# A change to a kernel

A Trainium2 kernel in Tile. Each change is traced through the code before it is run; then its result is given, and at the end why.

## The inputs

From the reference program:

~~~python
D_MODEL = 1024
BATCH = 1
SEQ = 2048
DEPTH = 1
DEC_BATCH = 1
DEC_SEQ = 64
PAST_LEN = 512
CHUNK = 64
D_A = D_MODEL
D_B = D_MODEL
D_MIX = D_A + D_B
CONV_A_W = 3
CONV_B_W = 4
SSM_HEADDIM = 64
SSM_HEADS = D_B // SSM_HEADDIM
SSM_GROUPS = 4
D_STATE = 128
D_XBC = D_B + 2 * SSM_GROUPS * D_STATE
SPLITS = [D_A, D_A, D_A, D_A, D_B, D_XBC, SSM_HEADS]
D_IN_PROJ = sum(SPLITS)
EPS = 1e-5
kernel_name = "hybrid_shortconv_ssd_stream_step"
_first_inputs = setup_inputs
_narrow_inputs = setup_inputs
~~~

The reference program's inputs, by name, type and shape:

~~~text
x_prompt: float32 [1, 2048, 1024]
x_sample: float32 [1, 64, 1024]
state_conv_a: float32 [1, 1, 2, 1024]
state_conv_b: float32 [1, 1, 3, 2048]
state_ssm: float32 [1, 1, 16, 64, 128]
c_prompt: float32 [1, 1024]
c_sample: float32 [1, 1024]
w_mod: float32 [1, 1024, 3072]
b_mod: float32 [1, 3072]
norm_in_w: float32 [1, 1024]
w_in: float32 [1, 1024, 7184]
conv_a_w: float32 [1, 3, 1024]
norm_a_w: float32 [1, 1024]
conv_b_w: float32 [1, 4, 2048]
conv_b_b: float32 [1, 2048]
dt_bias: float32 [1, 16]
a_log: float32 [1, 16]
d_skip: float32 [1, 16]
norm_b_w: float32 [1, 1024]
w_out: float32 [1, 2048, 1024]
norm_f_w: float32 [1024]
~~~

## The kernel

This version passes the check below. Parts that the changes do not touch are left out, as marked.

~~~python
from collections import deque
from contextlib import ExitStack
import concourse.bass as bass
import concourse.tile as tile
from concourse import mybir
from concourse._compat import with_exitstack
F32 = mybir.dt.float32
F32R = mybir.dt.float32r
AF = mybir.ActivationFunctionType
ALU = mybir.AluOpType
D = 1024
NP_TOK = 2048
NS_TOK = 64
NTOK = NP_TOK + NS_TOK
KT = D // 128
NCH = 17
NH = 16
EPS = 1e-5
PASS = ((0, 512, ((0, 512),)), (1024, 544, ((0, 272), (272, 272))))
PRODS = ("A11", "S1", "S2", "S4", "S3", "A12", "A22")
COL_B, COL_C, COL_H, COL_G, COL_Z, COL_X, COL_DT = 0, 1024, 2048, 3072, 4096, 5120, 7168
@with_exitstack
def kernel_body(
    ctx: ExitStack,
# ... lines 25 to 29 left out
):
    nc = tc.nc
    PE, ACT, DVE, POOL, SP = nc.tensor, nc.scalar, nc.vector, nc.gpsimd, nc.sync
# ... lines 33 to 37 left out
    def pool(stack, name, bufs=1, **kw):
        return stack.enter_context(tc.tile_pool(name=name, bufs=bufs, **kw))
# ... lines 40 to 55 left out
    scol = const.tile([128, KT, 2], F32, tag="scol", name="scol")
    bcol = const.tile([128, KT, 2], F32, tag="bcol", name="bcol")
# ... lines 58 to 65 left out
    stats = pool(ctx, "stats", bufs=4)
# ... lines 67 to 76 left out
    def rsqrt_mean(ss, n, out):
        ms = stats.tile([128, 1], F32, tag="ms", name="ms")
        DVE.tensor_scalar(out=ms[:n], in0=ss, scalar1=1.0 / D, scalar2=EPS, op0=ALU.mult, op1=ALU.add)
        POOL.tensor_tensor(out=out, in0=ms[:n], in1=mhalf[:n], op=ALU.pow)
    wo = {}
    def phase_project():
        stack = ExitStack()
        psum = pool(stack, "ps1", bufs=1, space=bass.MemoryType.PSUM, reuse_waits="tile")
        hstack = ExitStack()
        ring = [4, 5, 6, 7]
        def bank(no=None):
            if no is None:
                no = ring.pop(0)
                ring.append(no)
            return psum.tile([128, 512], F32, tag=f"bank{no}", name=f"bank{no}")
        for no in range(8):
            bank(no)
        lp = pool(stack, "lp", bufs=1, reuse_waits="tile")
        hs1 = pool(hstack, "hs1", bufs=1, side="right", reuse_waits="tile")
        carry_b = lp.tile([128, 16, 3], F32, tag="carry_b", name="carry_b")
        carry_a = lp.tile([128, 8, 2], F32, tag="carry_a", name="carry_a")
        wdt = lp.tile([128, 12, 48], F32R, tag="wdt", name="wdt")
        bg, later, now = deque(), deque(), [0]
        def push(cost, fn, tags=(), ready=0):
            bg.append((ready, cost, frozenset(tags), fn))
        def after(fn, tags=(), wait=1):
            later.append((now[0] + wait, frozenset(tags), fn))
        def run_later():
            for _ in range(len(later)):
                item = later.popleft()
                if item[0] <= now[0]:
                    item[2]()
                else:
                    later.append(item)
        def run_bg(credit):
            while bg and credit > 0 and bg[0][0] <= now[0]:
                item = bg.popleft()
                item[3]()
                credit -= item[1]
            return credit
        def flush(tag=None):
            def mine(tags):
                return tag is None or tag in tags
            while True:
                hit = [x for x in later if mine(x[1])]
                if hit:
                    later.remove(hit[0])
                    hit[0][2]()
                elif any(mine(x[2]) for x in bg):
# ... lines 126 to 144 stand in the diff
        raws = [hs1.tile([128, KT, 256], F32, tag=f"raw{i}", name=f"raw{i}") for i in range(2)]
        def load_rows(chunks, rows):
            out = []
            for i, (c, r) in enumerate(zip(chunks, rows)):
                t = row(r, [128, D], "xt")
                n = 128 if c < 16 else 64
                SP.dma_start(out=t[:n], in_=x_prompt[c * 128:c * 128 + 128, :] if c < 16 else x_sample)
                out.append((i * 128, n, t))
            return out
        def x_sums(xs, ss, i0=0, i1=4):
            for i, (off, n, t) in list(enumerate(xs))[i0:i1]:
                for h in range(2):
                    junk = lp.tile([128, 544], F32, tag="junk", name="junk")
                    ACT.activation(out=junk[:n, 0:512], in_=t[:n, h * 512:(h + 1) * 512], func=AF.Square,
                                   accum_out=ss[:n, i, h:h + 1])
        def x_ss():
            return stats.tile([128, 4, 2], F32, tag="ss", name="ss", bufs=2)
        def x_scale(xs, ss):
            w, n = len(xs), xs[0][1]
            ms = stats.tile([128, 4], F32, tag="ms4", name="ms4", bufs=2)
            DVE.tensor_tensor(out=ms[:n, 0:w], in0=ss[:n, 0:w, 0], in1=ss[:n, 0:w, 1], op=ALU.add)
            DVE.tensor_scalar(out=ms[:n, 0:w], in0=ms[:n, 0:w], scalar1=1.0 / D, scalar2=EPS, op0=ALU.mult, op1=ALU.add)
            POOL.tensor_tensor(out=ms[:n, 0:w], in0=ms[:n, 0:w], in1=mhalf[:n].to_broadcast([n, w]), op=ALU.pow)
            for i, (off, m, t) in enumerate(xs):
                DVE.tensor_scalar(out=t[:m], in0=t[:m], scalar1=ms[:m, i:i + 1], scalar2=None, op0=ALU.mult)
        def turn_x(xs, k):
            pt = bank()
            for off, n, t in xs:
                PE.transpose(pt[:, off:off + n], t[:n, k * 128:(k + 1) * 128], ident[:n, :n])
            return pt
        SRC = ((0, 0), (0, 1), (0, 0), (1, 1), None, (1, 0), (1, 0))
        wstate = {}
        def w_load(g):
            if g >= len(work):
                return
            raw = raws[g % 2] = hs1.tile([128, KT, 256], F32, tag=f"raw{g % 2}", name="raw")
            col = work[g][0]
            SP.dma_start(out=raw, in_=w_in[:, col:col + 256].rearrange("(k p) f -> p k f", p=128))
            wstate[g] = {"raw": raw, "w": {}}
        def quarter(raw, i, j):
            return raw[:, 4 * i:4 * i + 4, 128 * j:128 * j + 128]
        def sub(out, a, b):
            DVE.tensor_tensor(out=out, in0=a, in1=b, op=ALU.subtract)
        def w_src(g, j):
            st = wstate[g]
            return st["t3"] if SRC[j] is None else quarter(st["raw"], *SRC[j])
        def w_hi(g, j):
            w = lp.tile([128, 2, 4, 128], F32R, tag=f"w{j}", name=f"w{j}")
            wstate[g]["w"][j] = w
            ACT.copy(out=w[:, 0], in_=w_src(g, j))
        def w_lo(g, j):
            w = wstate[g]["w"][j]
            sub(w[:, 1], w_src(g, j), w[:, 0].bitcast(F32))
            st = wstate[g]
            raw = st["raw"]
            b11, b12, b21, b22 = (quarter(raw, *ij) for ij in ((0, 0), (0, 1), (1, 0), (1, 1)))
            if j == 0:
                st["t3"] = lp.tile([128, 4, 128], F32, tag="t3", name="t3")
                sub(st["t3"], b22, b12)
                sub(b12, b12, b11)
            elif j == 1:
                sub(b11, b22, b12)
            elif j == 5:
                sub(b21, b21, b11)
# ... lines 209 to 214 left out
        def product(p, g, s):
            q = PRODS[s]
            w = wstate[g]["w"][s]
            hi, lo = hq[q]
            for u, (o, n) in enumerate(PASS[p][2]):
                ps = banks[u][{0: "x", 1: "y", 2: "x", 3: "y", 4: "x", 5: "z", 6: "x"}[s]]
                for k in range(4):
                    for i, (a, h) in enumerate(((0, hi), (0, lo), (1, hi))):
                        PE.matmul(ps[:, 0:n], w[:, a, k, :], h[:, k, o:o + n],
                                  start=(s in (0, 1, 5) and k == 0 and i == 0), stop=(k == 3 and i == 2), skip_group_check=True)
        banks = {}
        def open_banks(p, g, s):
            for u in range(len(PASS[p][2])):
                b = banks.setdefault(u, {})
                if s == 0:
                    b["x"] = bank(g % 2 if p == 0 else u)
                elif s == 1:
                    b["y"] = bank(2 if p == 0 else 2 + u)
                elif s == 5:
                    b["z"] = bank(3 if p == 0 else 2 + u)
        keep = {}
        def evac(p, g, s):
            half = PASS[p][1]
            kind = work[g][1]
            if s < 3:
                keep[s] = lp.tile([128, 544], F32, tag=f"keep{s}", name=f"keep{s}")
            for u, (o, n) in enumerate(PASS[p][2]):
                b = banks[u]
                if s < 3:
                    ACT.copy(out=keep[s][:, o:o + n], in_=b["y" if s == 1 else "x"][:, 0:n])
                    continue
                f, ps, other, o2 = {3: (1, "y", 2, o), 4: (1, "x", 1, half + o), 5: (0, "z", 0, o), 6: (0, "x", None, half + o)}[s]
                r = kind["rows"][f]
                for col, m0, m in segs(o2, n, kind["base"], kind["gap"]):
                    if other is None:
                        ACT.copy(out=r[:, col:col + m], in_=b[ps][:, m0:m0 + m])
                    else:
                        DVE.tensor_tensor(out=r[:, col:col + m], in0=b[ps][:, m0:m0 + m],
                                          in1=keep[other][:, o + m0:o + m0 + m], op=ALU.add)
        def spill(dst, t, p, gap):
            c0 = 8 * p
            SP.dma_start(out=dst(c0, c0 + 8, 128), in_=t[:, 0:1024].rearrange("p (c t) -> p c t", t=128))
            if p:
                SP.dma_start(out=dst(16, 17, 64), in_=t[:, 1024 + gap:1088 + gap].rearrange("p (c t) -> p c t", t=64))
        def z_pair(t0):
            kind = {"base": 0, "gap": 0}
            def begin(p):
                kind["rows"] = [row(f, [128, 1088], "z_row") for f in range(2)]
            def done(p, f):
                t, n, r = t0 + f, 2 * PASS[p][1], kind["rows"][f]
                def dst(c0, c1, m):
# ... lines 266 to 272 left out
        def x_pair(t0):
            kind = {"base": 3, "gap": 3}
            def begin(p):
# ... lines 276 to 284 left out
            def done(p, f):
                t, r = t0 + f, kind["rows"][f]
                n = 1091 if p else 1024
                if t < 8:
                    half, slot = t // 4, t % 4
                else:
                    g = (t - 8) % 4
                    half, slot = g // 2, (4 if t < 12 else 6) + g % 2
                def dst(c0, c1, m):
# ... lines 294 to 296 left out
                def first():
# ... lines 298 to 301 left out
                    else:
                        st = stash[:, 0:96].rearrange("p (q s t) -> p q s t", q=2, s=3)
# ... lines 304 to 320 left out
        def a_pairs(t0):
# ... lines 322 to 334 left out
            def h_done(p, f):
# ... lines 336 to 341 left out
                def tap(k):
                    if k == 0:
# ... lines 344 to 346 left out
                        else:
                            st = stash[:, 96:128].rearrange("p (q s t) -> p q s t", q=2, s=2)
# ... lines 349 to 356 left out
            def gb_begin(kind, name):
                def begin(p):
# ... lines 359 to 372 left out
            def dst(f):
# ... lines 374 to 401 left out
        def dt_parts():
# ... lines 403 to 406 left out
            def load():
                held["raw"] = raw = lp.tile([128, 12, NH], F32, tag="dt_raw", name="dt_raw")
                SP.dma_start(out=raw[:, 0:8, :], in_=w_in[:, COL_DT:COL_DT + NH].rearrange("(k p) f -> p k f", p=128))
                POOL.memset(wdt[:, :, 32:48].bitcast(F32), 0.0)
                held["bias"] = stats.tile([128, NH], F32, tag="dtb", name="dtb", bufs=1)
# ... lines 412 to 414 left out
            def split_dt():
                raw = held["raw"]
# ... lines 417 to 419 left out
            def project_dt(p, r):
                half = PASS[p][1]
                dtT = held["dtT"] = row(r, [32, 1088], "dtT")
                for h2, (qa, qb, kb0) in enumerate((("A11", "A12", 4), ("S1", "A22", 8))):
                    for o, n in PASS[p][2]:
                        ps = bank()
                        for i, (q, k0) in enumerate(((qa, 0), (qb, kb0))):
                            hi, lo = hq[q]
# ... lines 428 to 431 left out
            def gather(p):
                dtT, bias = held["dtT"], held["bias"]
# ... lines 434 to 496 left out
        def gate_load(k, r):
            raw = row(r, [128, D], "raw_gate")
            SP.dma_start(out=raw, in_=w_mod.rearrange("(p k) n -> p k n", k=KT)[:, k, 2 * D:3 * D])
            gate_held[k] = raw
        def gate_part(k):
            raw = gate_held.pop(k)
            if k == 0:
                gate_held["no"] = ring.pop(0)
                gate_held["ps"] = bank(gate_held["no"])
            ps = gate_held["ps"]
            for j in range(4):
                PE.matmul(ps[32 * j:32 * j + 2, 0:256], cvec[:, :, k], raw[:, j * 256:(j + 1) * 256],
                          start=(k == 0), stop=(k == KT - 1))
            if k == KT - 1:
                gb = row(4, [128, 256], "gb")
                for j in range(4):
                    q, col = slice(32 * j, 32 * j + 2), slice(j * 256, (j + 1) * 256)
                    SP.dma_start(out=gb[q, 0:256], in_=b_mod[:, 2 * D + j * 256:2 * D + (j + 1) * 256]
                                 .partition_broadcast(2).rearrange("p o n -> p (o n)"))
                    DVE.tensor_tensor(out=gb[q, 0:256], in0=ps[q, 0:256], in1=gb[q, 0:256], op=ALU.add)
                    SP.dma_start(out=g_d[:, col], in_=gb[q, 0:256])
                ring.append(gate_held["no"])
        def load_state():
            it = gate_held["state"] = row(4, [128, 8, 128], "ssm_in")
            SP.dma_start(out=it, in_=state_ssm[0, 0].rearrange("(t e) q n -> (e q) t n", e=2))
        def turn_state():
            it = gate_held["state"]
            ot = row(5, [128, 8, 128], "ssm_t")
            for hf in range(2):
                pt = bank()
                for j in range(4):
                    PE.transpose(pt[:, j * 128:(j + 1) * 128], it[:, 4 * hf + j, :], ident)
                DVE.tensor_copy(out=ot[:, 4 * hf:4 * hf + 4, :], in_=pt.rearrange("p (j t) -> p j t", t=128))
            SP.dma_start(out=s0_d, in_=ot.rearrange("p j t -> p (j t)"))
        def sample_parts():
            c, n, held = 16, NS_TOK, {}
            sq = stats.tile([128, 2, NS_TOK], F32, tag="sqs", name="sqs", bufs=1)
            def load(hf):
                v = [row(2 + i, [128, 1024], f"smp{i}") for i in range(4)]
                xb = held["xb"] = v[0][:, 0:512].rearrange("p (s t) -> p s t", t=n)
                rb = held["rb"] = v[0][:, 512:1024].rearrange("p (h t) -> p h t", t=n)
                st = held["st"] = v[1][:, 0:512]
# ... lines 539 to 546 left out
                SP.dma_start(out=st, in_=s0_d[:, hf * 512:(hf + 1) * 512])
# ... lines 548 to 552 left out
            def decay(hf):
# ... lines 554 to 558 left out
                for h in range(8):
                    ACT.activation(out=rb[:n, h, :], in_=rb[:n, h, :], func=AF.Relu, scale=-1.0,
                                   bias=acum[:n, c, 8 * hf + h:8 * hf + h + 1])
                ACT.activation(out=rb[:n], in_=rb[:n], func=AF.Exp, scale=-1.0)
            def ssd1(hf):
                xb, lt, bc, xd, xe = (held[k] for k in ("xb", "rb", "bc", "xd", "xe"))
                h0 = 8 * hf
                px, pb = bank(), bank()
                px4 = px.rearrange("p (s t) -> p s t", t=128)
                pb4 = pb.rearrange("p (s t) -> p s t", t=128)
                for g in range(2):
                    PE.matmul(pb4[:n, 2 + g, 0:n], xb[:, 4 + g, :], xb[:, 6 + g, :], start=True, stop=True)
                for g in range(2):
                    PE.transpose(pb4[:n, g, :], xb[:, 4 + g, :], ident)
                for j in range(4):
                    PE.transpose(px4[:n, j, :], xb[:, j, :], ident)
                ACT.copy(out=bc[:n, 0:2, :], in_=pb4[:n, 0:2, :])
# ... lines 576 to 584 left out
            def ssd2(hf):
                xb, lt, bc, xd, xe, st = (held[k] for k in ("xb", "rb", "bc", "xd", "xe", "st"))
                py, po, ps = held["p"] = bank(), bank(), bank()
                py4, po4 = (t.rearrange("p (s t) -> p s t", t=128) for t in (py, po))
                for j in range(4):
                    for e in range(2):
                        PE.matmul(py4[64 * e:64 * e + 64, j, 0:n], xd[:n, 2 * j + e, :], lt[:n, 2 * j + e, :],
                                  start=True, stop=True)
                for j in range(4):
                    PE.matmul(po4[:, j, 0:n], st[:, j * 128:(j + 1) * 128], xb[:, 6 + j // 2, :], start=True, stop=True)
                for g in range(2):
                    PE.matmul(ps[:, g * 256:(g + 1) * 256], bc[:n, g, :],
                              xe[:n, 4 * g:4 * g + 4, :].rearrange("p h q -> p (h q)"), start=True, stop=True)
            def join(hf):
                xb, et, zt, st = (held[k] for k in ("xb", "et", "zt", "st"))
# ... lines 600 to 602 left out
                for j in range(4):
                    DVE.scalar_tensor_tensor(out=xb[:, j, :], in0=xb[:, j, :], scalar=dcol[:, 4 * hf + j:4 * hf + j + 1],
                                             in1=py4[:, j, 0:n], op0=ALU.mult, op1=ALU.add)
                DVE.tensor_tensor(out=et, in0=po4[:, :, 0:n], in1=et, op=ALU.mult)
                DVE.tensor_tensor(out=y, in0=y, in1=et, op=ALU.add)
                DVE.tensor_tensor(out=zt, in0=y, in1=zt, op=ALU.mult)
                DVE.tensor_tensor(out=st.rearrange("p (h q) -> p h q", q=64), in0=st.rearrange("p (h q) -> p h q", q=64),
                                  in1=cdec[:, c, h0:h0 + 8].unsqueeze(2).to_broadcast([128, 8, 64]), op=ALU.mult)
                DVE.tensor_tensor(out=st, in0=ps, in1=st, op=ALU.add)
                SP.dma_start(out=vb_d[:, 4 * hf:4 * hf + 4, :], in_=zt)
                ACT.activation(out=et, in_=zt, func=AF.Square)
                DVE.tensor_reduce(out=sq[:, hf, :], in_=et.rearrange("p s t -> p t s"), axis=mybir.AxisListType.X, op=ALU.add)
            def store(hf):
                pt = bank()
                for j in range(4):
                    PE.transpose(pt[:, j * 128:(j + 1) * 128], held["st"][:, j * 128:(j + 1) * 128], ident)
                ACT.copy(out=held["ot"], in_=pt)
                SP.dma_start(out=ssm_s[0, 0].rearrange("(t e) q n -> (e q) t n", e=2)[:, 4 * hf:4 * hf + 4, :],
                             in_=held["ot"].rearrange("p (j t) -> p j t", t=128))
                if hf:
                    pr = bank()
                    for i in range(2):
                        PE.matmul(pr[:n, 0:1], sq[:, i, :], ones[:, 0:1], start=(i == 0), stop=(i == 1))
                    rsqrt_mean(pr[:n, 0:1], n, rbs[:n])
            return load, decay, ssd1, ssd2, join, store
# ... lines 628 to 653 stand in the diff
        def sample_x():
            xin["s"] = load_rows([16], [2])
            xin["ss"] = x_ss()
            x_sums(xin["s"], xin["ss"])
        def sample_h():
            (off, n, t), = xin["s"]
            pt = bank()
            for k in range(KT):
                PE.transpose(pt[:, k * 64:(k + 1) * 64], t[:n, k * 128:(k + 1) * 128], ident[:n, :n])
            o = row(3, [128, KT, 64], "h_s")
            for k in range(KT):
                ACT.activation(out=o[:, k, :], in_=pt[:, k * 64:(k + 1) * 64], func=AF.Identity,
                               scale=scol[:, k, 1:2], bias=bcol[:, k, 1:2])
            store_h(o, 0, 1024, 64)
        hook(22, 5, sample_x)
        hook(23, 0, lambda: x_scale(xin["s"], xin["ss"]))
        hook(23, 2, sample_h)
        def group_load(gi):
            xin[gi] = load_rows(range(8 + 4 * gi, 12 + 4 * gi), range(2, 6))
            xin[gi, "ss"] = x_ss()
        def group_turn(gi, j):
            o = row(6 + j % 2, [128, 2, 512], "h_g")
            for i in range(2):
                k = 2 * j + i
                pt = turn_x(xin[gi], k)
                ACT.activation(out=o[:, i, :], in_=pt, func=AF.Identity, scale=scol[:, k, 0:1], bias=bcol[:, k, 0:1])
            store_h(o, 2 * j, 512 * gi, 512)
        for gi, (gl, gt) in enumerate(((24 * 7, 25 * 7), (25 * 7 + 4, 26 * 7 + 3))):
            hook(gl // 7, gl % 7, lambda gi=gi: group_load(gi))
            for i in range(2):
                hook((gt - 3 + i) // 7, (gt - 3 + i) % 7, lambda gi=gi, i=i: x_sums(xin[gi], xin[gi, "ss"], 2 * i, 2 * i + 2))
            hook((gt - 1) // 7, (gt - 1) % 7, lambda gi=gi: x_scale(xin[gi], xin[gi, "ss"]))
            for j in range(4):
                hook((gt + j) // 7, (gt + j) % 7, lambda gi=gi, j=j: group_turn(gi, j))
        def temp(r, name, k0, o):
            ts = []
            for i in range(2):
                t = row(r + i, [128, 2, 544], name)
                SP.dma_start(out=t, in_=hs_d[:, k0 + 2 * i:k0 + 2 * i + 2, o:o + 544])
                ts.append(t)
# ... lines 694 to 699 left out
        def put(q, ts):
            hi, lo = h_tile(q, 544)
            for i in range(2):
                split(ts[i], hi[:, 2 * i:2 * i + 2, :], lo[:, 2 * i:2 * i + 2, :])
        def second(s):
            a, b, c = tm["a"], tm["b"], tm.get("c")
            if s == 1:
                for i in range(2):
                    DVE.tensor_tensor(out=b[i], in0=b[i], in1=c[i], op=ALU.add)
                tm["c"] = temp(6, "t_a12", 4, 0)
            elif s == 2:
                for i in range(2):
                    sub(b[i], b[i], a[i])
            elif s == 3:
                for i in range(2):
                    sub(b[i], c[i], b[i])
            elif s == 4:
                b = tm["b"] = temp(4, "t_a21", 0, 544)
                for i in range(2):
                    sub(a[i], a[i], b[i])
            elif s == 6:
                tm["b"] = temp(4, "t_a22", 4, 544)
            q = PRODS[s]
            put(q, {"A11": tm["a"], "S1": b, "S2": b, "S4": b, "S3": a, "A12": c, "A22": tm["b"]}[q])
        hook(27, 0, second_in)
        for s in range(7):
            hook((27 * 7 + s + 1) // 7, (s + 1) % 7, lambda s=s: second(s))
        hook(30, 0, lambda: dt_project(1, 2))
        hook(30, 2, lambda: dt_gather(1))
        hook(30, 4, lambda: dt_softplus(3))
        hook(31, 2, lambda: dt_decays(3))
        hook(31, 4, lambda: dt_turn(4))
        sample = sample_parts()
        for hf, at in ((0, 48 * 7), (1, 49 * 7 + 5)):
            for fn, d in zip(sample, (0, 2, 4, 6, 8, 10)):
                hook((at + d) // 7, (at + d) % 7, lambda fn=fn, hf=hf: fn(hf))
        mods = ExitStack()
        mp = pool(mods, "mp", bufs=2, side="right", reuse_waits="tile")
        rows = mp.tile([128, 128], F32, tag="rows", name="rows", bufs=1)
        irow = mp.tile([80, 128], F32, tag="irow", name="irow", bufs=1)
        cpad = mp.tile([128, KT, 32], F32, tag="cpad", name="cpad", bufs=1)
        SP.dma_start(out=cst, in_=consts)
# ... lines 742 to 748 stand in the diff
            ps = bank()
            for kk in range(KT):
                for j in range(4):
                    raw = pieces[half + 2 * (j // 2)][kk // 2]
                    PE.matmul(ps[32 * j:32 * j + 32, 0:256], cpad[:, kk, :],
                              raw[:, kk % 2, 256 * (j % 2):256 * (j % 2) + 256], start=(kk == 0), stop=(kk == KT - 1))
            mrow = mp.tile([128, 256], F32, tag="mrow", name="mrow")
            ACT.copy(out=mrow, in_=ps[:, 0:256])
            pm = bank()
            for i in range(2):
                PE.transpose(pm[:, i * 128:(i + 1) * 128], mrow[:, i * 128:(i + 1) * 128], ident)
            m = stats.tile([128, 2, 4, 2], F32, tag="mcol", name="mcol", bufs=1)
            for i in range(2):
                DVE.tensor_copy(out=m[:, :, i::2, :],
                                in_=pm[:, i * 128:(i + 1) * 128].rearrange("p (a b q) -> p a b q", a=2, q=32)[:, :, :, 0:2])
            ks = slice(4 * half, 4 * half + 4)
            for a, col in ((0, bcol), (1, scol)):
                bm = ini[:, 64 + 8 * a + 4 * half:68 + 8 * a + 4 * half].unsqueeze(2).to_broadcast([128, 4, 2])
                DVE.tensor_tensor(out=col[:, ks, :], in0=m[:, a], in1=bm, op=ALU.add)
            nin = par[:, 120 + 4 * half:124 + 4 * half].unsqueeze(2).to_broadcast([128, 4, 2])
            DVE.scalar_tensor_tensor(out=scol[:, ks, :], in0=scol[:, ks, :], scalar=1.0, in1=nin, op0=ALU.add, op1=ALU.mult)
        pieces = {g: [None] * 4 for g in range(4)}
        small = []
        o = 0
        for ap in (conv_a_w[0], norm_a_w, conv_b_w[0], conv_b_b, norm_b_w, norm_in_w):
            n = ap.shape[0] * ap.shape[1] // 128
            small.append((rows[o:o + n, :], tile_rows(ap)))
            o += n
        small.append((irow[0:16, :], tile_rows(state_conv_a[0, 0])))
        small.append((irow[16:64, :], tile_rows(state_conv_b[0, 0])))
        small.append((irow[64:80, :], tile_rows(b_mod)[0:16, :]))
        def load_mods(half):
            for j in range(4):
                for g in (half, half + 2):
                    pieces[g][j] = load_piece(g, j)
                    for _ in range(min(2, len(small))):
                        dst, src = small.pop(0)
                        SP.dma_start(out=dst, in_=src)
        ring[:] = list(range(8))
# ... lines 788 to 868 stand in the diff
            if j >= 4:
                sub(src, src, quarter(raw, 0, j - 4))
            w = wstate[last]["w"][j] = lp.tile([128, 2, 4, 128], F32R, tag=f"w{j}", name=f"w{j}")
            split(src, w[:, 0], w[:, 1])
        def last_pair():
            w, units = wstate[last]["w"], PASS[1][2]
            pss = {(f, h): [bank(2 * (f + 2 * h) + u) for u in range(2)] for h in range(2) for f in range(2)}
            for q, h, js in (("S1", 1, (0, 1)), ("A22", 1, (4, 5)), ("A12", 0, (2, 3)), ("A11", 0, (0, 1))):
                hi, lo = hq[q]
                for f, j in enumerate(js):
                    for u, (o, n) in enumerate(units):
                        for k in range(4):
                            for i, (a, x) in enumerate(((0, hi), (0, lo), (1, hi))):
                                PE.matmul(pss[f, h][u][:, 0:n], w[j][:, a, k, :], x[:, k, o:o + n],
                                          start=(q in ("A12", "S1") and k == 0 and i == 0),
                                          stop=(q in ("A11", "A22") and k == 3 and i == 2))
            hstack.close()
            p1 = mix["sp1"] = pool(ctx, "sp1", side="right", reuse_waits="tile")
            state = mix["state"] = p1.tile([128, 2, 512], F32, tag="state", name="state")
            prefetch(0, 0)
            tails = [p1.tile([128, D], F32, tag="lt", name="wo_raw", bufs=2) for _ in range(2)]
            p1.tile([128, 8, 128], F32, tag="xb", name="xb_", bufs=2)
            wop = pool(ctx, "wop", side="right", reuse_waits="tile")
# ... lines 892 to 896 left out
            def load_o(k):
                raw_o[k] = lp.tile([128, D], F32, tag=homes[k], name="wo_raw") if homes[k] else tails.pop(0)
                SP.dma_start(out=raw_o[k], in_=w_out[k * 128:(k + 1) * 128, :])
            va = mix["va"] = state[:, 1, :].rearrange("p (s t) -> p s t", t=NS_TOK)
            ends = [as_[3][3][1]["last"](f) for f in range(2)]
            def evac_last(h, sample):
                for f in range(2):
                    for u, (o, n) in enumerate(units):
                        ends[f][0](pss[f, h][u], 544 * h + o, n, sample)
            for k in range(5):
                load_o(k)
            for k in range(12):
                split_wo(k, raw_o.pop(k))
                if k + 5 < 8 or 5 <= k <= 8:
                    load_o(k + 5 if k < 3 else k + 3)
                if k == 4:
                    decay(0, 0)
                    prefetch(0, 1)
                    SP.dma_start(out=va[:, 0:6, :], in_=va_d[16, :, 0:6, 0:NS_TOK])
                if k == 6:
                    decay(0, 1)
                if k == 8:
                    evac_last(1, True)
                    evac_last(1, False)
            evac_last(0, False)
            for f in range(2):
# ... lines 923 to 929 stand in the diff
                now[0] = 7 * g + s
                open_banks(p, g, s)
                product(p, g, s)
                run_later()
                if s == 1:
                    w_load(g + 2)
                if s == 2:
                    work[g][1]["begin"](p)
                tg, tj = (g, 6) if s == 0 else (g + 1, s - 1)
                if tg < last:
# ... lines 940 to 947 stand in the diff
                if tg < last:
                    w_lo(tg, tj)
                elif s > 0:
                    last_w(s - 1)
                evac(p, g, s)
                if s == 4:
                    work[g][1]["done"](p, 1)
                if s == 6:
                    work[g][1]["done"](p, 0)
        flush()
        last_pair()
        stack.close()
    mix = {}
    loads, held, vb_of = {}, {}, {}
    def split_wo(k, raw):
        hi, lo = wo[k]
        nw = na_w(k) if k < 8 else nb_w(k - 8)
        ACT.activation(out=hi, in_=raw, func=AF.Copy, scale=nw)
        DVE.scalar_tensor_tensor(out=lo, in0=raw, scalar=nw, in1=hi.bitcast(F32), op0=ALU.mult, op1=ALU.subtract)
    def ntok(c):
        return 128 if c < 16 else 64
    def prefetch(c, hf):
        p = mix["sp1"]
        xb = p.tile([128, 8, 128], F32, tag="xb", name="xb", bufs=2)
# ... lines 972 to 975 left out
    def prefetch_z(c, hf):
        zt = mix["sp"].tile([128, 4, 128], F32, tag="zt", name="zt", bufs=2)
        SP.dma_start(out=zt, in_=z_d[c, :, hf * 4:hf * 4 + 4, :])
        loads[c, hf].append(zt)
    def decay(c, hf):
        h0, rb = hf * 8, loads[c, hf][1]
        lt = mix["sp1"].tile([128, 8, 128], F32, tag="lt", name="lt", bufs=2)
        for h in range(8):
            ACT.activation(out=lt[:, h, :], in_=rb[:, h, :], func=AF.Relu, scale=-1.0, bias=acum[:, c, h0 + h:h0 + h + 1])
        ACT.activation(out=lt, in_=lt, func=AF.Exp, scale=-1.0)
        held[c, hf] = lt
    def phase_mix():
        stack = ExitStack()
        psum = pool(stack, "ps2", bufs=5, space=bass.MemoryType.PSUM, reuse_waits="tile")
        sp = mix["sp"] = pool(stack, "sp", bufs=1, reuse_waits="tile")
        def bank(tag):
            return psum.tile([128, 512], F32, tag=tag, name=tag, bufs=5 if tag == "sd" else 3)
# ... lines 993 to 996 left out
        def prefetch_x(c):
            xr = sp.tile([128, D], F32, tag="xr", name="xr", bufs=2)
# ... lines 999 to 1009 left out
        def ssd1(c, hf):
            h0, xb, lt = hf * 8, loads[c, hf][0], held[c, hf]
            px, pb = bank("sd"), bank("sd")
            px4 = px.rearrange("p (s t) -> p s t", t=128)
            pb4 = pb.rearrange("p (s t) -> p s t", t=128)
            for g in range(2):
                PE.matmul(pb4[:, 2 + g, :], xb[:, 4 + g, :], xb[:, 6 + g, :], start=True, stop=True)
            for g in range(2):
                PE.transpose(pb4[:, g, :], xb[:, 4 + g, :], ident)
            for s in range(4):
                PE.transpose(px4[:, s, :], xb[:, s, :], ident)
# ... lines 1021 to 1023 left out
            ACT.copy(out=bc[:, 0:2, :], in_=pb4[:, 0:2, :])
# ... lines 1025 to 1034 left out
        def ssd2(c, hf):
            xb = loads[c, hf][0]
            lt, et, bc, xd, xe = held[c, hf]
            py, ps = bank("sd"), bank("sd")
            py4 = py.rearrange("p (s t) -> p s t", t=128)
            po4 = None
            for j in range(4):
                for e in range(2):
                    PE.matmul(py4[64 * e:64 * e + 64, j, :], xd[:, 2 * j + e, :], lt[:, 2 * j + e, :], start=True, stop=True)
            if c:
                po4 = bank("sd").rearrange("p (s t) -> p s t", t=128)
                for j in range(4):
                    PE.matmul(po4[:, j, :], state[:, hf, j * 128:(j + 1) * 128], xb[:, 6 + j // 2, :], start=True, stop=True)
            for g in range(2):
                PE.matmul(ps[:, g * 256:(g + 1) * 256], bc[:, g, :],
                          xe[:, 4 * g:4 * g + 4, :].rearrange("p h q -> p (h q)"), start=True, stop=True)
            held[c, hf] = et, py4, po4, ps
        def join1(c, hf):
            xb = loads[c, hf][0]
            et, py4, po4, ps = held[c, hf]
            yt = sp.tile([128, 4, 128], F32, tag="yt", name="yt", bufs=2)
            for j in range(4):
                DVE.scalar_tensor_tensor(out=yt[:, j, :], in0=xb[:, j, :], scalar=dcol[:, 4 * hf + j:4 * hf + j + 1],
                                         in1=py4[:, j, :], op0=ALU.mult, op1=ALU.add)
            if c:
                DVE.tensor_tensor(out=et, in0=po4, in1=et, op=ALU.mult)
                DVE.tensor_tensor(out=yt, in0=yt, in1=et, op=ALU.add)
            held[c, hf] = yt, ps
        def join2(c, hf):
# ... lines 1064 to 1068 left out
            st = state[:, hf, :]
# ... lines 1070 to 1147 left out
        for k, tag, bufs in ((12, "xr", 2), (13, "xr", 2), (14, "gate", 1), (15, "nf", 1)):
# ... lines 1149 to 1192 left out
        tail = sp.tile([128, 128], F32, tag="yt", name="tail", bufs=2)
        ACT.copy(out=tail, in_=pt[:, 0:128])
# ... lines 1195 to 1275 left out
def kernel(**inputs):
# ... lines 1277 to 1284 left out
    for name, a in [(n, _np.ascontiguousarray(inputs[n])) for n in _INS] + [("consts", consts)]:
        arrays[f"in_{name}_dram"] = a
        args.append(nc.dram_tensor(f"in_{name}_dram", a.shape, _mybir.dt.from_np(a.dtype), kind="ExternalInput").ap())
    for i, shape in enumerate(_OUTS):
        args.append(nc.dram_tensor(f"out_{i}_dram", shape, _mybir.dt.float32, kind="ExternalOutput").ap())
# ... lines 1290 to 1293 left out
~~~

## The check

Each version is built for the chip and then run in the instruction-level simulator with its race detector on. The run must end, and the outputs must be finite and agree with the reference within bounds. A version can fail by a data race, a semaphore race, a deadlock, NaN or inf, wrong values, a read of memory that it has not written, or a refusal by the build. The simulator fills memory that was never written with NaN and refuses most reads of bytes that still belong to an earlier tile. Tile gives a tile its slot at its first write; tiles of one tag take their slots in the order in which the code first writes them, while other ready work may be reordered; a deadlock over slots is found when the kernel is built. The race detector takes semaphore waits and drains, with what follows from them, as order. Queue order serves between TensorE's matmuls and transposes, except in the row-tile case below; on another engine it does not order a compute instruction's write after an earlier compute instruction's read, whatever the distance. It also counts as data races, when nothing orders them, two engines on one PSUM bank and 32-partition quadrant, reads included; two matmuls from different row tiles of one tiling mode into one bank and quadrant; and two Pool instructions in which different Q7 cores both read or both write the same 16 partitions, the cores being counted from each operand's start partition. A wait on an engine's compute instruction covers its earlier compute instructions. Most reads of SBUF or PSUM bytes last written under another tensor's name are refused, padding included.

## Change 1, to the kernel above

~~~diff
--- before.py
+++ after.py
@@ -126,19 +126,19 @@
                     bg.popleft()[3]()
                 else:
                     return
-        def row(i, shape, name):
+        def row(i, shape, name, dtype=F32):
             flush(i)
-            return (hs1 if 2 <= i <= 5 else lp).tile(shape, F32, tag=f"row{i}", name=name)
+            return (hs1 if 2 <= i <= 5 else lp).tile(shape, dtype, tag=f"row{i}", name=name)
         hq = {}
         def h_tile(q, half):
-            p = hs1 if q in ("A11", "A12", "A22") else hs2[0]
-            hq[q] = [p.tile([128, 4, half], F32R, tag=f"{kind}{q}", name=f"{kind}{q}") for kind in ("hi", "lo")]
+            hq[q] = [home[q].tile([128, 4, half], F32R, tag=f"{kind}{q}", name=f"{kind}{q}") for kind in ("hi", "lo")]
             return hq[q]
         def split(src, hi, lo):
             ACT.copy(out=hi, in_=src)
             DVE.tensor_tensor(out=lo, in0=src, in1=hi.bitcast(F32), op=ALU.subtract)
-        hs2 = []
+        home = {}
         for q in ("A22", "A12", "A11"):
+            home[q] = hs1
             h_tile(q, 544)
         for i in (0, 1, 6, 7, 2, 3, 4, 5):
             row(i, [128, 1094], f"row{i}_")
@@ -628,26 +628,27 @@
         zs = [z_pair(2 * i) for i in range(4)]
         xs_ = [x_pair(2 * i) for i in range(8)]
         as_ = [a_pairs(2 * i) for i in range(4)]
-        mixed = []
+        mixed = [[], []]
         for g in range(2):
             for i in range(4):
-                mixed += [xs_[4 * g + i], as_[g][i]]
+                mixed[0] += [as_[g][i], xs_[4 * g + i]]
+                mixed[1] += [xs_[4 * g + i], as_[g][i]]
         tail = as_[2] + as_[3]
-        work = [zs[0]] + mixed + tail + zs[1:] + zs + mixed + tail
+        work = [zs[0]] + mixed[0] + tail + zs[1:] + zs + mixed[1] + tail
         NP0 = 28
         hooks = {}
         def hook(g, s, fn):
             hooks.setdefault((g, s), []).append(fn)
         dt_load, dt_split, dt_project, dt_gather, dt_softplus, dt_decays, dt_turn = dt_parts()
         for k in range(8):
-            hook(17 + k // 2, 1 + 3 * (k % 2), lambda k=k: gate_load(k, 2 + k % 2))
-            hook(17 + k // 2 + (k % 2), 6 if k % 2 == 0 else 2, lambda k=k: gate_part(k))
+            hook(18 + k // 2, 1 + 3 * (k % 2), lambda k=k: gate_load(k, 2 + k % 2))
+            hook(18 + k // 2 + (k % 2), 6 if k % 2 == 0 else 2, lambda k=k: gate_part(k))
         hook(16, 3, dt_load)
         hook(17, 0, dt_split)
         hook(18, 3, lambda: dt_project(0, 5))
         hook(18, 5, lambda: dt_gather(0))
-        hook(21, 3, load_state)
-        hook(22, 1, turn_state)
+        hook(22, 3, load_state)
+        hook(23, 1, turn_state)
         xin = {}
         def store_h(t, k0, o, n):
             SP.dma_start(out=hs_d[:, k0:k0 + t.shape[1], o:o + n], in_=t[:, :, 0:n])
@@ -742,7 +743,7 @@
         for s, cv in enumerate((c_prompt, c_sample)):
             SP.dma_start(out=cvec[:, s, :], in_=cv.rearrange("o (p k) -> p (o k)", k=KT))
         def load_piece(g, j):
-            t = mp.tile([128, 2, 512], F32, tag="praw", name="praw", bufs=14)
+            t = mp.tile([128, 2, 512], F32, tag="praw", name="praw", bufs=8)
             SP.dma_start(out=t, in_=w_mod.rearrange("(p k) n -> p k n", k=KT)[:, 2 * j:2 * j + 2, g * 512:(g + 1) * 512])
             return t
         def mod_half(half, pieces):
@@ -788,81 +789,144 @@
         POOL.memset(ones, 1.0)
         POOL.memset(mhalf, -0.5)
         POOL.memset(cpad, 0.0)
+        stg_stack = ExitStack()
+        stg = pool(stg_stack, "stg", bufs=1, reuse_waits="tile")
+        stage = {q: stg.tile([128, 4, 512], F32, tag=f"st{q}", name=f"st{q}") for q in ("A11", "A21", "A12", "A22")}
         first = [load_rows(range(4), range(4)), load_rows(range(4, 8), range(4, 8))]
+        load_mods(0)
         w_load(0)
-        load_mods(0)
-        load_mods(1)
-        w_load(1)
         DVE.tensor_copy(out=cpad[:, :, 0:2], in_=cvec.rearrange("p s k -> p k s"))
-        stage = {q: hs1.tile([128, 4, 512], F32, tag=tag, name=f"st{q}")
-                 for q, tag in (("A11", "hiA12"), ("A12", "hiA22"), ("A21", "loA12"))}
-        def st(q, k):
-            return stage[q][k // 2][:, k % 2, :] if q in ("A22", "S") else stage[q][:, k, :]
         for h, xs in enumerate(first):
             ss = x_ss()
             x_sums(xs, ss)
             x_scale(xs, ss)
-            pts = []
-            if h:
-                stage["A22"] = [row(2 + i, [128, 2, 512], "stA22") for i in range(2)]
             for k in range(KT):
                 pt = turn_x(xs, k)
-                dst = st(("A11", "A12", "A21", "A22")[2 * h + k // 4], k % 4)
+                dst = stage[("A11", "A12", "A21", "A22")[2 * h + k // 4]][:, k % 4, :]
                 if k % 2:
                     ACT.copy(out=dst, in_=pt)
                 else:
                     DVE.tensor_copy(out=dst, in_=pt)
-        for j in range(6):
-            w_hi(0, j)
-            w_lo(0, j)
         pt = bank()
         PE.transpose(pt[:, 0:128], rows, ident)
         PE.transpose(pt[:, 128:208], irow, ident[0:80, 0:80])
         DVE.tensor_copy(out=par, in_=pt[:, 0:128])
         DVE.tensor_copy(out=ini, in_=pt[:, 128:208])
-        def modulate(q, k, eng):
+        plain = {g: {} for g in range(2)}
+        def plain_w(g, j):
+            tag = (j, (4, 5, 6, 3)[j])[g]
+            w = plain[g][j] = lp.tile([128, 2, 4, 128], F32R, tag=f"w{tag}", name=f"w{tag}")
+            split(quarter(wstate[g]["raw"], j // 2, j % 2), w[:, 0], w[:, 1])
+        def block(q, k):
             kk = k + (4 if q in ("A12", "A22") else 0)
-            t = st(q, k)
-            if eng is ACT:
-                ACT.activation(out=t, in_=t, func=AF.Identity, scale=scol[:, kk, 0:1], bias=bcol[:, kk, 0:1])
-            else:
-                DVE.tensor_scalar(out=t, in0=t, scalar1=scol[:, kk, 0:1], scalar2=bcol[:, kk, 0:1], op0=ALU.mult, op1=ALU.add)
+            t = stage[q][:, k, :]
+            hi, lo = (x[k // 2][:, k % 2, :] for x in rows21) if q == "A21" else (x[:, k, :] for x in hq[q])
+            def step():
+                if q in ("A21", "A12"):
+                    ACT.activation(out=t, in_=t, func=AF.Identity, scale=scol[:, kk, 0:1], bias=bcol[:, kk, 0:1])
+                else:
+                    DVE.tensor_scalar(out=t, in0=t, scalar1=scol[:, kk, 0:1], scalar2=bcol[:, kk, 0:1], op0=ALU.mult, op1=ALU.add)
+            return step, t, hi, lo
+        def run(tasks):
+            held = None
+            for step, t, hi, lo in tasks + [(None,) * 4]:
+                if step:
+                    step()
+                    ACT.copy(out=hi, in_=t)
+                if held:
+                    DVE.tensor_tensor(out=held[2], in0=held[0], in1=held[1].bitcast(F32), op=ALU.subtract)
+                held = (t, hi, lo) if step else None
+        def plain_product(g, q, j):
+            i, f = j // 2, j % 2
+            c = 2 * (q in ("A21", "A22")) + f
+            if i == 0:
+                plain[g]["ps", c] = bank(4 * g + c)
+            ps = plain[g]["ps", c]
+            w = plain[g][j]
+            for k in range(4):
+                hi, lo = (x[k // 2][:, k % 2, :] for x in rows21) if q == "A21" else (x[:, k, :] for x in hq[q])
+                for n, (a, x) in enumerate(((0, hi), (0, lo), (1, hi))):
+                    PE.matmul(ps, w[:, a, k, :], x, start=(i == 0 and k == 0 and n == 0), stop=(i == 1 and k == 3 and n == 2))
+            if i:
+                ACT.copy(out=work[g][1]["rows"][f][:, 512 * (c // 2):512 * (c // 2) + 512], in_=ps)
+        plain_w(0, 0)
         mod_half(0, pieces)
-        hi, lo = h_tile("A11", 512)
-        for k in range(4):
-            modulate("A11", k, DVE)
-            modulate("A21", k, DVE)
-        for k in range(4):
-            split(st("A11", k), hi[:, k, :], lo[:, k, :])
+        ring[:] = [4, 5, 6, 7]
+        load_mods(1)
+        w_load(1)
+        for q in ("A11", "A12", "A22"):
+            h_tile(q, 512)
+        run([block("A11", k) for k in range(4)])
+        plain_product(0, "A11", 0)
+        plain_w(0, 1)
+        plain_product(0, "A11", 1)
+        rows21 = [[row(4 + 2 * n + i, [128, 2, 512], "a21", F32R) for i in range(2)] for n in range(2)]
+        run([block("A21", k) for k in range(4)])
+        plain_product(0, "A21", 0)
+        plain_product(0, "A21", 1)
+        plain_w(0, 2)
+        plain_w(0, 3)
         mod_half(1, pieces)
         mods.close()
-        hs2.append(pool(hstack, "hs2", bufs=1, side="right", reuse_waits="tile"))
-        for q in ("S1", "S2", "S4", "S3"):
+        w_load(2)
+        for q in ("S1", "S2"):
+            home[q] = home.get("S1") or pool(hstack, "hs2", bufs=1, side="right", reuse_waits="tile")
+        for q in ("S2", "S1"):
             h_tile(q, 544)
-        ring[:] = [4, 5, 6, 7]
-        stage["S"] = [row(4 + i, [128, 2, 512], "stS") for i in range(2)]
-        for k in range(4):
-            modulate("A22", k, DVE)
-            modulate("A12", k, ACT)
-        def first_in(s):
-            q = PRODS[s]
-            hi, lo = h_tile(q, 512)
+        plain_w(1, 0)
+        plain_w(1, 1)
+        plain_product(1, "A11", 0)
+        plain_product(1, "A11", 1)
+        run([block(q, k) for q in ("A12", "A22") for k in range(4)])
+        work[0][1]["begin"](0)
+        for q in ("A12", "A22"):
+            for j in (2, 3):
+                plain_product(0, q, j)
+        plain_w(1, 2)
+        plain_w(1, 3)
+        w_load(3)
+        for j in (0, 1):
+            plain_product(1, "A21", j)
+        for f in range(2):
+            work[0][1]["done"](0, f)
+        S = [row(2 + i, [128, 2, 512], "stS") for i in range(2)]
+        S3 = [row(6 + i, [128, 2, 512], "stS3") for i in range(2)]
+        def sum_task(q, k):
+            t = (S3 if q == "S3" else S)[k // 2][:, k % 2, :]
+            a, b, op = {"S1": (stage["A21"][:, k, :], stage["A22"][:, k, :], ALU.add),
+                        "S2": (t, stage["A11"][:, k, :], ALU.subtract),
+                        "S4": (stage["A12"][:, k, :], t, ALU.subtract),
+                        "S3": (stage["A11"][:, k, :], stage["A21"][:, k, :], ALU.subtract)}[q]
+            def step():
+                DVE.tensor_tensor(out=t, in0=a, in1=b, op=op)
+            return step, t
+        def first_w(j):
+            w_hi(2, j)
+            w_lo(2, j)
+        for q in ("S1", "S2"):
+            h_tile(q, 512)
+            run([sum_task(q, k) + tuple(x[:, k, :] for x in hq[q]) for k in range(4)])
+            first_w(0 if q == "S1" else 1)
+        first_w(2)
+        work[1][1]["begin"](0)
+        for q in ("A12", "A22"):
+            for j in (3, 2):
+                plain_product(1, q, j)
+        now[0] = 14
+        run_later()
+        for q in ("S4", "S3"):
             for k in range(4):
-                S = st("S", k)
-                if q == "S1":
-                    DVE.tensor_tensor(out=S, in0=st("A21", k), in1=st("A22", k), op=ALU.add)
-                elif q == "S2":
-                    sub(S, S, st("A11", k))
-                elif q == "S4":
-                    sub(S, st("A12", k), S)
-                elif q == "S3":
-                    S = st("A21", k)
-                    sub(S, st("A11", k), S)
-                else:
-                    S = st(q, k)
-                split(S, hi[:, k, :], lo[:, k, :])
-        first_in(1)
-        first_in(2)
+                sum_task(q, k)[0]()
+        stg_stack.close()
+        for q in ("S3", "S4"):
+            home[q] = home.get("S3") or pool(hstack, "hs3", bufs=1, side="right", reuse_waits="tile")
+            h_tile(q, 544)
+        for q in ("S4", "S3"):
+            h_tile(q, 512)
+            t = S if q == "S4" else S3
+            run([(lambda: None, t[k // 2][:, k % 2, :]) + tuple(x[:, k, :] for x in hq[q]) for k in range(4)])
+        for j in (3, 4, 5):
+            first_w(j)
         def last_w(j):
             raw = wstate[last]["raw"]
             src = quarter(raw, *((0, 0), (0, 1), (1, 0), (1, 1), (1, 0), (1, 1))[j])
@@ -923,7 +987,7 @@
                 ends[f][1]()
         credit = 0.0
         last = len(work) - 1
-        for g in range(last):
+        for g in range(2, last):
             p = int(g >= NP0)
             slot_us = 2.75 if p == 0 else 3.05
             for s in range(7):
@@ -940,8 +1004,6 @@
                     w_hi(tg, tj)
                 for fn in hooks.get((g, s), ()):
                     fn()
-                if g == 0 and s < 4:
-                    first_in(s + 3)
                 cost = (W_COST[tj] if tg < last else 0.7) + (0.7 if 3 <= s <= 5 else 0.0) + (0.2 if p and s >= 3 else 0.0)
                 credit = min(credit + slot_us - cost, slot_us)
                 credit = run_bg(credit)
~~~

### Trace

1. Hunks in order.
   - `row` takes a dtype. `h_tile` takes its pool from `home[q]`.
   - `mixed` becomes two orders. In pass 0 each `as_` pair now precedes its `xs_` pair. The gate and state hooks move one group later.
   - `praw` drops from 14 to 8 buffers.
   - A left pool `stg` holds four [128,4,512] stages. Groups 0 and 1 become plain block products in banks 0-3 and 4-7. S1/S2 live in `hs2` and S3/S4 in `hs3`.
   - The main loop starts at g=2, and its `first_in` calls are gone.

2. Space.
   - `stg` is 4 x 8192 = 32768 B per partition.
   - `mp` is `rows` 512 + `irow` 512 + `cpad` 1024 + `praw` 8 x 4096 + `mrow` 2 x 1024 = 36864. Together with `stg` that is 69632.
   - The old `hs2` held eight tiles of 4 x 544 x 4 = 8704, which is also 69632, above the same `hs1` and `lp`. The new peak therefore equals the passing peak.
   - After `mods.close()`, `stg` plus four S tiles is 32768 + 34816 = 67584. After `stg_stack.close()`, `hs2` plus `hs3` is 69632 again.
   - `lp` tags such as `w0` first appear after `stg` opens above `lp` on the left. `stats` tags such as `ms4` likewise appear with `lp` already open, so late tags in a lower pool do build.

3. Pool nesting.
   - On the right, `hs1`, then `mp`, closed before `hs2`, then `hs3`. On the left, `lp`, then `stg`.
   - `home.get("S1") or pool(...)` opens one pool for S1 and reuses it for S2. The S3 line does the same.
   - Closing `stg` follows the last reader of a stage, the S4/S3 steps. The later splits read only `S` and `S3` in rows.

4. Do eight `praw` buffers deadlock?
   - `load_mods(0)` writes eight pieces (g=0 and 2, j=0..3). `mod_half(0)` reads exactly those, and `load_mods(1)` is written after it.
   - The small loads number 6+3=9. The first call can issue 16, so `rows` and `irow` are complete before `PE.transpose(pt[:, 0:128], rows, ident)`.
   - SP may stall on the ninth piece, but `mod_half(0)` needs nothing behind that point.

5. Weights.
   - `plain_w(0, j)` uses tags w0,w1,w2,w3. `plain_w(1, j)` uses w4,w5,w6,w3. The second w3 is written after `plain_product(0,"A22",3)`, the last reader of the first.
   - `first_w(0)`, `(1)` and `(2)` take w0,w1,w2, whose group 0 reads are over. `first_w(3..5)` follow group 1's last products.
   - raw0 is reloaded by `w_load(2)` after `plain_w(0,3)`. raw1 is reloaded by `w_load(3)` after `plain_w(1,3)`.
   - The loop starts with (tg,tj)=(2,6), the one weight missing, and `w_load(4)` follows at s=1.

6. Plain arithmetic.
   - c = 2*(token half) + f. A11 with j=0 and 1 starts c=0 and 1. A21 starts c=2 and 3. A12 and A22 with j=2,3 add contraction rows 512-1023 into the same banks.
   - `quarter(raw, j // 2, j % 2)` selects that contraction half and column half.
   - `start` is set once, at i=0, k=0, n=0, one group per bank. The Trainium skill's PSUM page says `first_mm` clears its whole bank; no second group shares one, so no partial sum is lost.

7. Banks.
   - The 16 `turn_x` calls and one transpose leave the ring at 1, so `mod_half(0)` uses banks 1 and 2. Both are evacuated before `scol` is made. Bank 0 is free for the first plain product.
   - `mod_half(1)` takes 4 and 5 from `[4,5,6,7]`. Group 1 opens 4 and 5 afterwards. No `bank()` is printed between that and its evacuation.
   - Group 2 then opens 0, 2 and 3, all of whose plain tiles are read by then.

8. Modulation order.
   - A11 and A21 use `scol` 0-3, from `mod_half(0)`. A12 and A22 use 4-7 and run after `mod_half(1)`.
   - Each hi/lo in `run` is written before its product. For middle k=2 of A21, `x[1][:, 0, :]` is written by the block and read by the product under the same row tiles.
   - Row tiles of dtype F32R keep the matmul operands matched. The lo subtraction reads `hi.bitcast(F32)`, a legal SBUF operand for the Vector engine.

9. Sums.
   - S1 = A21+A22, S2 = S1-A11, S4 = A12-S2, S3 = A11-A21, as before. S2 overwrites `S[k]` after S1's split in code order, which is a tracked dependency.
   - S3 no longer overwrites A21; it uses rows 6 and 7.

10. Rows.
   - a21 occupies rows 4-7 after the x chunks were transposed. Its last reader, `plain_product(1,"A21",1)`, precedes S3's creation.
   - `S` takes rows 2,3. Could `work[1][1]["begin"](0)` take 2, 3, 6 or 7 and cycle with S? The rows chosen inside `a_pairs` are left out. In the tail, gate loads hold rows 2,3 while `as_` pairs run, which suggests the `as_` rows are not those. Moving the gates past group 16, now an x pair, fits x using them.

11. Group 1's `done`.
   - `work[0]` gets `begin` and both `done` calls, but `work[1]` gets only `begin`, and the loop never returns to it. Its copy also lands at column 0 with no base offset.
   - Both are right only if `as_[0][0]` is a pair with no base offset whose rows are held for a later pair. The swap of `mixed[0]` keeps x (`"base": 3`) out of this slot. The body of `a_pairs` is left out, so no failure can be shown.

12. Hooks.
   - Gate loads run (18,1) to (21,4), and the last part is at (22,2) with row 4. `load_state` takes row 4 at (22,3), and `sample_x` takes row 2 at (22,5). `turn_state` at (23,1) precedes `group_load` at (24,0).
   - `gate_part(0)` reserves its ring bank at (18,6), after `dt_project` at (18,3). These spans do not overlap.

13. Later work. `now[0] = 14` matches the loop's first value, 7*2+0=14.

14. Weighing. No printed line yields a fault. The riskiest new access is group 1's direct copy into `rows[f]` with no `done`, which rests on the unseen `a_pairs`; wrong values would be the outcome if that were mistaken. Among printed accesses the tightest is w3's reuse, closed by `plain_w(1, 3)` standing after `plain_product(0, q, j)`. The forecast is a pass.

Verdict before the run: it passes the check (chance of passing: 77 in 100).

### Result

The version passed the check.

## Why change 1 passed

A near version deadlocked:

~~~text
DeadlockException: Deadlock detected!
Tile bank3_499 (needed by I-500, InstMatmult from kernel.py::754) is waiting for a slot of tag 'bank3' (without tag= or offset=, a tile's tag is its name) of pool 'ps1' (bufs=1); all of that tag's slots are held by bank3_480.
Tile raw_669 (needed by I-670, InstDMACopy from kernel.py::182) is waiting for a slot of tag 'raw1' of pool 'hs1' (bufs=1); all of that tag's slots are held by raw_402.
If the tiles on a line above must be live at the same time, raise bufs= for their tag or give some of them another tag.
  line 1352, in kernel: with _tile.TileContext(nc) as tc:
~~~

From that version to this one:

~~~diff
--- before.py
+++ after.py
@@ -852,4 +852,5 @@
         plain_w(0, 0)
         mod_half(0, pieces)
+        ring[:] = [4, 5, 6, 7]
         load_mods(1)
         w_load(1)
@@ -873,5 +874,4 @@
         for q in ("S2", "S1"):
             h_tile(q, 544)
-        ring[:] = [4, 5, 6, 7]
         plain_w(1, 0)
         plain_w(1, 1)
~~~

The easiest place to break is the bank choice of `mod_half(1, pieces)`. It runs while group 0's sums are open: `bank(4 * g + c)` gave them banks 0 to 3 at A11 and A21. They close only at A12 and A22, whose blocks need the `scol` and `bcol` that `mod_half(1)` makes.

`ring[:] = [4, 5, 6, 7]`, set before the second `mod_half`, makes its two `bank()` calls take 4 and 5. Group 1 opens those only later.

In the near version the ring is still the eight-bank one. Seventeen calls (sixteen `turn_x`, one for `rows`/`irow`) plus two in `mod_half(0)` leave bank 3 next. So `bank3_499`, for the matmul I-500, waits on `bank3_480`, likely the A21 sum with c=3. That sum cannot finish without the modulation. The one slot closes the cycle.

The `raw1` line is likely downstream: `w_load(3)` waits for `raw_402`, released after `plain_w(1, 3)`, which reuses `w3` after group 0's last product.

The rule, one slot per bank tag held until its tile's last use, comes from the code (`bufs=1`) and the message.

On a chip. No chip run of this version is shown, and a pass in the simulator leaves that open.

The trace in hindsight. Step 7 decided the bank question: it counted the ring to 1, put `mod_half(0)` on banks 1 and 2 and `mod_half(1)` on 4 and 5. The recount agrees. It did not say that banks 0 to 3 are still open then and that closing them needs `mod_half(1)`, which is the real risk. Step 14 ranked group 1's direct copy and the reuse of `w3` higher.

Steps 10 and 11 rested on left-out lines of `a_pairs` and on a guess about its rows. The pass settles those doubts for this version: `work[1]` without a `done` call and the copy at column 0 give right values.

To carry over. When a sum is left open in fixed PSUM banks across a step that draws from a rotating ring, count the ring to that step. Check that it cannot land on an open bank whose closing inputs that step produces.
